# A change to a kernel

A Trainium2 kernel in raw Bass. Each change is traced through the code before it is run; then its result is given, and at the end why.

## The inputs

From the reference program:

~~~python
D_MODEL = 1024
BATCH = 1
SEQ = 1024
DEPTH = 2
CTX_LEN = 256
GRID_W = 64
HEAD_DIM = 64
GROUP_W = D_MODEL // 4
N_FOURIER_HEADS = GROUP_W // HEAD_DIM
N_Q_HEADS = GROUP_W // HEAD_DIM
N_KV_HEADS = 2
Q_PER_KV = N_Q_HEADS // N_KV_HEADS
KV_W = N_KV_HEADS * HEAD_DIM
WINDOW = 128
ATTN_BLOCK = 128
POOL_WINDOWS = (2, 4, 8, 16)
POOL_CH = GROUP_W // len(POOL_WINDOWS)
N_SGU_HEADS = 4
SGU_HEAD = GROUP_W // N_SGU_HEADS
SGU_CHUNK = 128
N_EXPERT_GROUPS = 4
EXPERTS_PER_GROUP = 8
N_EXPERTS = N_EXPERT_GROUPS * EXPERTS_PER_GROUP
TOP_K_FINE = 2
D_EXPERT = D_MODEL // 2
MOE_BLOCK = 128
ROPE_BASE = 10000.0
LN_EPS = 1e-6
NEG_INF = -1e30
RES_ALPHA = (2 * DEPTH) ** 0.25
INIT_BETA = (8 * DEPTH) ** -0.25
COL_FOURIER = 0
COL_Q = COL_FOURIER + GROUP_W
COL_K = COL_Q + N_Q_HEADS * HEAD_DIM
COL_V = COL_K + KV_W
COL_POOL = COL_V + KV_W
COL_U = COL_POOL + GROUP_W
COL_G = COL_U + GROUP_W
D_IN = COL_G + GROUP_W
kernel_name = 'hybrid_parallel_heads_flow_backbone'
def setup_inputs(seed: int = 0) -> dict:
    key = jax.random.key(seed)
    ks = jax.random.split(key, 24)
    f32 = jnp.float32
    L, D = DEPTH, D_MODEL
    def nrm(k, shape, fan_in, gain=1.0):
        return jax.random.normal(k, shape, f32) * (gain * fan_in ** -0.5)
    def std(k, shape, s=1.0):
        return jax.random.normal(k, shape, f32) * s
    return {
        'x': std(ks[0], (BATCH, SEQ, D)),
        'c': std(ks[1], (BATCH, D)),
        'ctx': std(ks[2], (BATCH, CTX_LEN, D)),
        'c_ctx': std(ks[3], (D,)),
        'w_ada': nrm(ks[4], (L, D, 6 * D), D, 0.5),
        'b_ada': std(ks[5], (L, 6 * D), 0.02),
        'w_in': nrm(ks[6], (L, D, D_IN), D),
        'w_fourier': nrm(ks[7], (L, GROUP_W, GROUP_W), GROUP_W),
        'attn_sink': std(ks[8], (L, N_Q_HEADS)),
        'w_pool': nrm(ks[9], (L, len(POOL_WINDOWS), POOL_CH, POOL_CH), POOL_CH),
        'pool_scale': 1.0 + std(ks[10], (L, GROUP_W), 0.1),
        'w_sgu': nrm(ks[11], (L, N_SGU_HEADS, SGU_CHUNK, SGU_CHUNK), SGU_CHUNK),
        'b_sgu': 1.0 + std(ks[12], (L, N_SGU_HEADS, SGU_CHUNK), 0.1),
        'w_out': nrm(ks[13], (L, D, D), D, INIT_BETA),
        'ln1_g': 1.0 + std(ks[14], (L, D), 0.1),
        'ln1_b': std(ks[15], (L, D), 0.02),
        'w_router_group': nrm(ks[16], (L, D, N_EXPERT_GROUPS), D),
        'w_router_expert': nrm(ks[17], (L, D, N_EXPERT_GROUPS, EXPERTS_PER_GROUP), D),
        'w_exp_gate': nrm(ks[18], (L, N_EXPERTS, D, D_EXPERT), D),
        'w_exp_up': nrm(ks[19], (L, N_EXPERTS, D, D_EXPERT), D),
        'w_exp_down': nrm(ks[20], (L, N_EXPERTS, D_EXPERT, D), D_EXPERT, INIT_BETA),
        'ln2_g': 1.0 + std(ks[21], (L, D), 0.1),
        'ln2_b': std(ks[22], (L, D), 0.02),
    }
def setup_inputs(seed=0):
    import zlib
    import numpy as np
    out = dict(_drawn_inputs(seed))
    spreads = {}
    factors = {'ctx': 8.0,
     'c_ctx': 4.513,
     'b_ada': 5.105,
     'attn_sink': 52.038,
     'pool_scale': 7.255,
     'b_sgu': 8.0}
    for name, (base, spread) in spreads.items():
        noise = np.random.default_rng([zlib.crc32(name.encode()), seed]).standard_normal(out[name].shape)
        drawn = base * np.exp(spread * noise) if base else spread * noise
        out[name] = jnp.asarray(drawn.astype(out[name].dtype))
    for name, factor in factors.items():
        out[name] = (out[name] * factor).astype(out[name].dtype)
    return out
~~~

## The kernel

This version passes the check below. Parts that the changes do not touch are left out, as marked.

~~~python
from contextlib import ExitStack
import numpy as np
import concourse.bass as bass
from concourse import mybir
F32 = mybir.dt.float32
I32 = mybir.dt.int32
ALU = mybir.AluOpType
ACT = mybir.ActivationFunctionType
AX = mybir.AxisListType.X
P = 128
D = 1024
KT = D // P
DEPTH = 2
LAYERS = DEPTH
SEQ, CTX = 1024, 256
LT, CT = SEQ // P, CTX // P
NT = LT + CT
HD = 64
NH, NKV = 4, 2
GW = D // 4
C_F, C_Q, C_K, C_V, C_P, C_U = 0, 256, 512, 640, 768, 1024
D_IN = 1536
DE = D // 2
# ... lines 24 to 29 left out
NBT = (NSLOTMAX + 4 + 7) // 8 * 8
# ... lines 31 to 48 left out
def constant_tables():
# ... lines 50 to 65 left out
    before = np.where(r[None, :] >= r[:, None], 0, NEG)
    after = np.where(r[None, :] <= r[:, None], 0, NEG)
    masks = [(full, after), (before, after), (before, full)]
    k[:, K_MASK:K_EDGE] = np.concatenate([np.concatenate(m, 1) for m in masks], 1)
    for g, w in enumerate((2, 4, 8, 16)):
# ... lines 71 to 101 left out
        self.sem, self.n, self.base = sem, 0, 0
# ... lines 103 to 114 left out
def over(ap, n):
    return ap.unsqueeze(ap.ndim).to_broadcast(list(ap.shape) + [n])
def across(ap, n):
    return ap.unsqueeze(1).to_broadcast([ap.shape[0], n] + list(ap.shape[1:]))
# ... lines 119 to 128 left out
    def sem(name):
        taken.append(nc.alloc_semaphore(name + suffix))
        return taken[-1]
# ... lines 132 to 153 left out
def modulation(nc, g):
    a = g.a
    NC = 6 * D // 512
    with ExitStack() as ctx:
        sb = lambda n, s, dt=F32: ctx.enter_context(nc.sbuf_tensor(n, s, dt))
        sem = semaphores(nc, ctx, "")
        NW = 4
        w = [sb(f"ada_w{i}", [P, KT, 512]) for i in range(NW)]
        cond = sb("cond", [P, 2, KT])
        act_c = sb("cond_silu", [P, KT, 2])
        row = sb("ada_row", [2, DEPTH, 6 * D])
        ps = [ctx.enter_context(nc.psum_tensor(f"ada_ps{i}", [P, 512], F32)) for i in range(NW)]
        c_in, k_in, x_in, b_in = sem("c_in"), sem("consts_in"), sem("x_in"), sem("bias_in")
        w_in = [sem(f"ada_w_in{i}") for i in range(NW)]
# ... lines 168 to 170 left out
        with nc.Block() as block:
            @block.sync
            def _(sp):
                sp.dma_start(cond[:, 0, :], a["c"].rearrange("a (p k) -> p (a k)", k=KT)).then_inc(c_in, 16)
                sp.dma_start(cond[:, 1, :], a["c_ctx"].rearrange("(p k) -> p k", k=KT)).then_inc(c_in, 16)
                for s in range(2):
                    sp.dma_start(row[s:s + 1, :, :], a["b_ada"].rearrange("(a l) n -> a l n", a=1)).then_inc(b_in, 16)
                for l in range(DEPTH):
                    wl = a["w_ada"][l].rearrange("(p k) n -> p k n", k=KT)
                    with loop(nc, sp, 0, NC // NW) as i:
                        for c in range(NW):
                            sp.wait_ge(w_used, i * NW + l * NC + c + 1)
                            sp.dma_start(w[c][:, :, :], wl[:, :, bass.ds(i * (NW * 512) + c * 512, 512)]).then_inc(w_in[c], 16)
# ... lines 184 to 190 left out
            def _(act):
                act.wait_ge(c_in, 32)
                nc.scalar.activation(act_c[:, :, :].rearrange("p k s -> p s k"), cond[:, :, :], ACT.Silu).then_inc(silu_done, 1)
                for l in range(DEPTH):
                    act.wait_ge(ps_free, NW + NC * (l + 1))
                    act.dma_start(g.mods[l], row[:, l, :]).then_inc(stored, 16)
                    act.wait_ge(stored, 16 * (l + 1))
                    for s in range(2):
                        for h in range(2):
                            act.dma_start(g.cols[:, l, s, h, :],
                                          g.mods[l, s, h * D:(h + 1) * D].rearrange("(p k) -> p k", k=KT)).then_inc(cols_in, 16)
            @block.tensor
            def _(pe):
                pe.nop().then_inc(w_used, NW)
                pe.wait_ge(silu_done, 1)
                with loop(nc, pe, 0, CHUNKS // NW) as i:
                    for c in range(NW):
                        pe.wait_ge(w_in[c], i * 16 + 16)
                        pe.wait_ge(ps_free, i * NW + c + 1)
                        for k in range(KT):
                            for j in range(4):
                                mm = nc.tensor.matmul(ps[c][32 * j:32 * j + 2, 0:P], act_c[:, k, :],
                                                      w[c][:, k, j * P:(j + 1) * P], start=k == 0, stop=k == KT - 1)
# ... lines 214 to 229 left out
def combine(nc, v, s, g, t, ya, yb, g2, lng, lnb, r, used, dst):
# ... lines 231 to 236 left out
    nc.vector.tensor_tensor(ya, ya, g2, ALU.mult).then_inc(s.sem, s.up())
# ... lines 238 to 245 left out
def take_wait(pool, waited):
    pool.nop().then_inc(waited, 1)
def gather_experts(nc, pool, g, t, q, idx, ya, yb, landed, copied, waited):
    nc.gpsimd.tensor_copy(idx[q][:, :], g.pos[:, bass.ds(t, 1), :].rearrange("p a k -> p (a k)")).then_inc(copied, 1)
    pool.wait_ge(copied, t + 1)
    take_wait(pool, waited)
    pool.indirect_dma_start(ya[q][:, :], None, g.y[:, :], bass.IndirectOffsetOnAxis(ap=idx[q][:, 0:1], axis=0)).then_inc(landed[q], 16)
    pool.indirect_dma_start(yb[q][:, :], None, g.y[:, :], bass.IndirectOffsetOnAxis(ap=idx[q][:, 1:2], axis=0)).then_inc(landed[q], 16)
def project(nc, g, m, l):
    a = g.a
    with ExitStack() as ctx:
        sb = lambda n, s, dt=F32: ctx.enter_context(nc.sbuf_tensor(f"{n}_{l}", s, dt))
        sem = semaphores(nc, ctx, f"_proj{l}")
        psum = lambda n, s: ctx.enter_context(nc.psum_tensor(f"{n}_{l}", s, F32))
        w = sb("w_in", [P, KT, D_IN])
        if not l:
            zeros, zeros_set, y_zeroed = sb("zeros", [P, D]), sem("zeros_set"), sem("y_zeroed")
        hT = [sb(f"hT{i}", [P, KT, P]) for i in range(2)]
        xn = [sb(f"xn{i}", [P, D]) for i in range(2)]
        if l:
            yb = [sb(f"yb{i}", [P, D]) for i in range(2)]
            idx = [sb(f"idx{i}", [P, 2], I32) for i in range(2)]
            waited = sem("waited")
            g2 = sb("g2", [P, 2, D])
            ln2 = sb("ln2", [P, 2, D])
        x_norm, v_norm = Norm(sb, sem, "x_norm", D), Norm(sb, sem, "v_norm", GW)
        if l:
# ... lines 273 to 279 stand in the diff
        v_step = sem("v_step")
        if l:
            landed = [sem(f"y_landed{i}") for i in range(2)]
# ... lines 283 to 288 stand in the diff
                if steps:
                    steps.enter(i, per)
                for q in range(2):
                    body(i * 2 + q, q)
            if steps:
                steps.leave(LOOP)
            for t in range(2 * LOOP, NT):
                body(t, t % 2)
# ... lines 297 to 313 stand in the diff
                    nc.gpsimd.memset(zeros[:, :], 0.0).then_inc(zeros_set, 1)
                for lo, hi in ((0, PAD), (PAD + SEQ, PL + PAD), (PW - PAD, PW)):
                    nc.gpsimd.memset(m.pT[:, :, lo:hi], 0.0).then_inc(zero, 1)
                for lo in (0, P + SEQ):
                    nc.gpsimd.memset(m.kT[:, lo:lo + P], 0.0).then_inc(zero, 1)
                for b in (0, LT + 1):
                    nc.gpsimd.memset(m.v[:, b, :], 0.0).then_inc(zero, 1)
                if l:
                    fetch = lambda t, q: gather_experts(nc, pool, g, t, q, idx, xn, yb, landed, copied, waited)
                    fetch(0, 0)
# ... lines 324 to 339 left out
                pool.wait_ge(zero, 7)
            @block.vector
            def _(v):
                s = Steps(v_step)
                def normalise(t, q):
                    if l:
                        v.wait_ge(landed[q], (t - q) * 16 + 32)
                        if isinstance(t, int) and t == 0:
                            v.wait_ge(vec_ld, 64)
                        combine(nc, v, s, g, t, xn[q][:, :], yb[q][:, :], g2[:, stream(t), :], ln2[:, 0, :], ln2[:, 1, :],
# ... lines 350 to 353 left out
                def modulate(t, q):
                    v.wait_ge(turned, t + 1)
                    for k in range(4, KT):
                        i = nc.vector.tensor_scalar(hT[q][:, k, :], T[:, k, :], g.cols[:, l, stream(t), 1, k:k + 1],
                                                    g.cols[:, l, stream(t), 0, k:k + 1], ALU.mult, ALU.add)
                    i.then_inc(mod_v, 1)
                def step(t, q):
                    last = isinstance(t, int) and t == NT - 1
                    if not last:
                        modulate(t + 1, 1 - q)
# ... lines 364 to 367 left out
                    pdst = PAD if not stream(t) else PL + PAD - LT * P
                    if kv_only(t):
                        nc.vector.tensor_copy(m.kcT[:, at_tile(t, P, -LT * P)], C[:, 2, :]).then_inc(c_free, 1)
                    else:
                        nc.vector.tensor_copy(m.qT[:, :, at_tile(t)], C[:, 0:2, :])
                        nc.vector.tensor_copy(kdst[0][:, at_tile(t, P, kdst[1])], C[:, 2, :])
                        nc.vector.tensor_copy(m.pT[:, 0, at_tile(t, P, pdst)], C[:, 3, :]).then_inc(c_free, 1)
                        v.wait_ge(d_done, t + 1)
                        nc.vector.tensor_copy(m.pT[:, 1, at_tile(t, P, pdst)], Dk[:, :]).then_inc(d_free, 1)
                        v.wait_ge(a_free, t + 2)
# ... lines 378 to 385 stand in the diff
            @block.scalar
            def _(act):
                def modulate(t, q):
                    act.wait_ge(turned, t + 1)
                    for k in range(4):
                        i = nc.scalar.activation(hT[q][:, k, :], T[:, k, :], ACT.Identity,
                                                 bias=g.cols[:, l, stream(t), 0, k:k + 1], scale=g.cols[:, l, stream(t), 1, k:k + 1])
                    i.then_inc(mod_a, 1)
                def step(t, q):
                    if not (isinstance(t, int) and t == NT - 1):
                        modulate(t + 1, 1 - q)
# ... lines 397 to 408 left out
                modulate(0, 0)
                tiles(act, step)
            @block.tensor
            def _(pe):
                def turn(t, q):
                    pe.wait_ge(xn_ready, t + 1)
                    for k in range(KT):
                        i = nc.tensor.transpose(T[:, k, :], xn[q][:, k::KT], g.k[:, K_ID:K_ID + P])
                    i.then_inc(turned, 1)
                def run(out, lhsT, rhs):
                    for k in range(KT):
                        i = nc.tensor.matmul(out, lhsT(k), rhs(k), start=k == 0, stop=k == KT - 1)
                    return i
                def step(t, q):
                    pe.wait_ge(mod_a, t + 1)
                    pe.wait_ge(mod_v, t + 1)
                    if not (isinstance(t, int) and t == NT - 1):
                        turn(t + 1, 1 - q)
# ... lines 427 to 434 stand in the diff
                    pe.wait_ge(c_free, t + 1)
                    if not kv_only(t):
                        for j in range(2):
                            run(C[:, j, :], lambda k: w[:, k, C_Q + j * P:C_Q + (j + 1) * P], lambda k: h[:, k, :])
                    i = run(C[:, 2, :], lambda k: w[:, k, C_K:C_V], lambda k: h[:, k, :])
                    if not kv_only(t):
                        i = run(C[:, 3, :], lambda k: w[:, k, C_P:C_P + P], lambda k: h[:, k, :])
                    i.then_inc(c_done, 1)
                    if not kv_only(t):
# ... lines 444 to 450 stand in the diff
    ctx_out = l < DEPTH - 1
    R, RC = SEQ // P, CTX // P
    with ExitStack() as ctx:
        sb = lambda n, s, dt=F32: ctx.enter_context(nc.sbuf_tensor(f"{n}_{l}", s, dt))
        sem = semaphores(nc, ctx, f"_trans{l}")
        psum = lambda n, s: ctx.enter_context(nc.psum_tensor(f"{n}_{l}", s, F32))
        dft, dftc = sb("dft", [P, R, 4 * P]), sb("dft_ctx", [P, RC, 2 * P])
        rope = sb("rope", [P, 2, SEQ])
        wf = sb("w_fourier", [P, 2, GW])
        wc = sb("w_chan", [P, 2, 2, GW])
# ... lines 461 to 482 left out
        RUNS = [(t, n) for t in range(3) for n in range(2)]
        def qk(t, n):
            return m.qT[:, t, n * 512:n * 512 + 512] if t < 2 else m.kT[:, P + n * 512:P + n * 512 + 512]
        with nc.Block() as block:
# ... lines 487 to 498 left out
            def _(pool):
                nc.gpsimd.memset(wp[:, :, :], 0.0).then_inc(wpz, 1)
                pool.wait_ge(rope_in, 16)
                for i, (t, n) in enumerate(RUNS):
# ... lines 503 to 505 left out
            def _(v):
# ... lines 507 to 541 left out
                def halves(o, x, lo, hi, sh, rows, t):
                    for base, n in streams:
                        b0, b1 = base - lo, base + n + hi
# ... lines 545 to 573 left out
                for n, (st, c0, e0) in enumerate(ends):
# ... lines 575 to 577 left out
                for i, (t, n) in enumerate(RUNS):
# ... lines 579 to 588 left out
            def _(act):
                for i, (st, k1, h) in enumerate(jobs):
# ... lines 591 to 594 left out
                for i, (t, (c0, n)) in enumerate([(t, sp_) for t in range(2) for sp_ in spans]):
                    act.wait_ge(pl_mm, i + 1)
                    o = c0 + (PAD if c0 < SEQ else 3 * PAD)
                    nc.scalar.activation(m.pT[:, t, o:o + n], Dp[i % 4][:, 0:n], ACT.Copy, scale=psc[:, t:t + 1]).then_inc(pl_out, 1)
                for i, (h, (c0, n)) in enumerate([(h, sp_) for h in range(2) for sp_ in spans]):
                    act.wait_ge(four_mm, i + 1)
                    nc.scalar.activation(m.four[:, h, c0:c0 + n], M[i % 2][:, 0:n], ACT.Copy).then_inc(four_out, 1)
            @block.tensor
            def _(pe):
                pe.wait_ge(wf_in, 16)
                for h in range(2):
                    for c in range(2):
                        mm = nc.tensor.matmul(M[h][:, c * GW:(c + 1) * GW], g.k[:, (K_CD, K_SD)[c]:(K_CD, K_SD)[c] + P], wf[:, h, :],
# ... lines 608 to 616 stand in the diff
                    if i >= 4:
                        pe.wait_ge(dft_out, i - 3)
                    o = Dp[i % 4][:, 0:2 * P]
                    if st:
                        mm = nc.tensor.matmul(o, zc[:, k1, h * P:(h + 1) * P], dftc[:, k1, :], start=True, stop=True)
                    else:
                        parts = PARTS[k1]
                        for j, zi in enumerate(parts):
# ... lines 625 to 630 stand in the diff
                for i, (t, (c0, n)) in enumerate([(t, sp_) for t in range(2) for sp_ in spans]):
                    if i >= 4:
                        pe.wait_ge(pl_out, i - 3)
                    o = c0 + (PAD if c0 < SEQ else 3 * PAD)
                    nc.tensor.matmul(Dp[i % 4][:, 0:n], wp[:, t, :], pa[:, t, o:o + n], start=True, stop=True).then_inc(pl_mm, 1)
                pe.wait_ge(wc_done, 2)
                for i, (h, (c0, n)) in enumerate([(h, sp_) for h in range(2) for sp_ in spans]):
                    if i >= 2:
                        pe.wait_ge(four_out, i - 1)
                    for j in range(4):
# ... lines 641 to 644 left out
def attend(nc, g, m, l):
    a = g.a
    N = NT if l < DEPTH - 1 else LT
    BW = 3 * P
    KW = BW + CTX
    with ExitStack() as ctx:
        sb = lambda n, s, dt=F32: ctx.enter_context(nc.sbuf_tensor(f"{n}_{l}", s, dt))
        sem = semaphores(nc, ctx, f"_att{l}")
        psum = lambda n, s: ctx.enter_context(nc.psum_tensor(f"{n}_{l}", s, F32))
        wo = sb("w_out", [P, KT, D])
        wr = sb("w_router", [P, KT, NR])
        ws = sb("w_sguT", [P, NH, P])
        bs, sink = sb("b_sgu", [P, NH]), sb("sink", [P, NH])
        vec = sb("mod2", [P, 3, D])
        ln1 = sb("ln1", [P, 2, D])
        qs = [sb(f"q_head{i}", [P, NH, P]) for i in range(2)]
        pr = [sb(f"probs{i}", [P, 2, KW]) for i in range(2)]
        pT = sb("probsT", [P, 2, KW // P, P])
        nm, sums, sd, se = sb("neg_max", [P, NH]), sb("sums", [P, 2, NH]), sb("sink_diff", [P, NH]), sb("sink_exp", [P, NH])
        mx, mx2, den = sb("max_local", [P, 2]), sb("max_ctx", [P, 2]), sb("denominator", [P, NH])
        os = sb("heads_tok", [P, 2, GW])
        ys = [sb(f"mixT{i}", [P, KT, P]) for i in range(2)]
        hb = [sb(f"h2_{i}", [P, D]) for i in range(2)]
        hT = sb("h2T", [P, KT, P])
        S = psum("scores", [P, 2, 512])
        SC = psum("scores_ctx", [P, 2, CTX])
        T = [psum(f"turn{i}", [P, 4, P]) for i in range(2)]
        O = psum("head_out", [P, 2, GW])
        Y = psum("proj", [P, 2, 512])
# ... lines 674 to 680 stand in the diff
            sem(n) for n in ("o_turned", "o_free", "fp_ready", "q_ready", "y0_full", "y1_full", "y_used"))
        e.norm2_done, e.scaled2, e.h2_ready, e.h2a_full, e.h2b_full, e.h2T_ready, e.r_full = (
            sem(n) for n in ("norm2_done", "scaled2", "h2_ready", "h2a_full", "h2b_full", "h2T_ready", "r_full"))
        e.r_used, e.v_step, e.w_in, e.vec_in, e.small_in, e.vec_free, e.one_added = (
            sem(n) for n in ("r_used", "v_step", "w_in", "vec_in", "small_in", "vec_free", "one_added"))
        stored = [sem(f"h2_stored{i}") for i in range(2)]
        is_ctx = lambda t: isinstance(t, int) and t >= LT
        LOOP = (1, 3)
        def iterations(eng, body, steps=None, per=0):
            for t in range(2 * LOOP[0]):
# ... lines 691 to 694 left out
                for q in range(2):
                    body(i * 2 + q, q)
            if steps:
                steps.leave(LOOP[1] - LOOP[0])
            for t in range(2 * LOOP[1], N + 2):
                body(t, t % 2)
        att = lambda t: not isinstance(t, int) or t < N
        prj = lambda t: not isinstance(t, int) or 1 <= t <= N
        rtr = lambda t: not isinstance(t, int) or t >= 2
        known = lambda t, lo: not isinstance(t, int) or t >= lo
# ... lines 705 to 721 stand in the diff
                        sp.dma_start(g.h2[at_tile(t - 1), :], hb[1 - q][:, :]).then_inc(stored[1 - q], 16)
# ... lines 723 to 729 stand in the diff
            @block.gpsimd
            def _(pool):
                def add_one(s):
                    pool.wait_ge(e.vec_in, 80 if s == 0 else 128)
                    nc.gpsimd.tensor_scalar(vec[:, 2, :], vec[:, 2, :], 1.0, None, ALU.add).then_inc(e.one_added, 1)
                    pool.wait_ge(e.one_added, s + 1)
                def step(t, q):
                    if att(t + 1):
                        attention_part(t + 1, 1 - q)
                    if prj(t):
# ... lines 740 to 743 left out
                def gain_part(t):
                    x = g.x[:, bass.ds(t - 1, 1), :].rearrange("p a d -> p (a d)")
                    pool.wait_ge(e.norm1_done, t)
                    take_wait(pool, e.waited)
                    nc.gpsimd.tensor_tensor(x, x, ln1[:, 0, :], ALU.mult).then_inc(e.gained, 1)
                    pool.wait_ge(e.gained, t)
                    take_wait(pool, e.waited)
                    nc.gpsimd.tensor_tensor(x, x, ln1[:, 1, :], ALU.add).then_inc(e.x_ready, 1)
                def attention_part(t, q):
                    if known(t, 2):
                        pool.wait_ge(e.scored, t * 2 - 2)
                    for kv in range(NKV):
                        own_rows = g.k[:, K_KV + kv:K_KV + kv + 1].unsqueeze(2).to_broadcast([P, 2, P])
                        i = nc.gpsimd.tensor_tensor(qs[q][:, 2 * kv:2 * kv + 2, :], m.qT[:, :, at_tile(t)], own_rows, ALU.mult)
                    i.then_inc(e.q_ready, 1)
                    if known(t, 2):
# ... lines 760 to 763 left out
                def modulate_part(t, q):
# ... lines 765 to 768 left out
                    nc.gpsimd.tensor_tensor(h[:, :], h[:, :], vec[:, 2, :], ALU.mult).then_inc(e.scaled2, 1)
                    pool.wait_ge(e.scaled2, t)
                    nc.gpsimd.tensor_tensor(h[:, :], h[:, :], vec[:, 1, :], ALU.add).then_inc(e.h2_ready, 1)
# ... lines 772 to 778 left out
            def _(v):
                s = Steps(e.v_step)
                small = lambda i: i.then_inc(s.sem, s.up())
                def maxima(t, pair):
# ... lines 783 to 792 left out
                    if pair or known(t, 1):
# ... lines 794 to 799 left out
                    small(nc.vector.scalar_tensor_tensor(mx2[:, :], mx2[:, :], SCALE, sink[:, h], ALU.mult, ALU.max))
                    v.wait_ge(s.sem, s.at())
                    nc.vector.tensor_scalar(nm[:, h], mx2[:, :], -1.0, None, ALU.mult).then_inc(e.maxed, 1)
                    nc.vector.tensor_tensor(sd[:, h], sink[:, h], mx2[:, :], ALU.subtract).then_inc(e.maxed, 1)
                def heads(t, q):
                    if known(t, 1):
                        v.wait_ge(e.o_turned, t)
                    v.wait_ge(e.expd, t * 2 + 2)
                    small(nc.vector.tensor_tensor(den[:, :], sums[:, 1, :], se[:, :], ALU.add))
                    v.wait_ge(s.sem, s.at())
                    if not is_ctx(t):
                        small(nc.vector.tensor_tensor(den[:, :], den[:, :], sums[:, 0, :], ALU.add))
                        v.wait_ge(s.sem, s.at())
# ... lines 813 to 818 stand in the diff
                    v.wait_ge(s.sem, s.at())
                    small(nc.vector.tensor_tensor(os[:, 1, :], os[:, 1, :], m.u[:, bass.ds(t, 1), :].rearrange("p a c -> p (a c)"), ALU.mult))
                    nc.vector.tensor_tensor(r4(os[:, 0, :]), r4(O[:, 0, :]), over(den[:, :], HD), ALU.mult).then_inc(e.o_ready, 1)
                def step(t, q):
                    if att(t):
                        maxima(t, 0)
                    if rtr(t):
                        v.wait_ge(e.h2a_full, t - 1)
                        if known(t, 3):
                            v.wait_ge(e.r_full, t - 2)
# ... lines 829 to 833 left out
                    if prj(t):
                        u, h = t - 1, hb[1 - q]
                        x = g.x[:, bass.ds(t - 1, 1), :].rearrange("p a d -> p (a d)")
                        if isinstance(t, int) and t in (1, LT + 1):
                            v.wait_ge(e.vec_in, 80 if t == 1 else 128)
                        if known(t, 3):
                            v.wait_ge(stored[1 - q], (t - 1 - (1 - q)) * 8)
                            v.wait_ge(e.h2b_full, t - 2)
                        v.wait_ge(e.y1_full, t)
                        nc.vector.tensor_tensor(h[:, :], Y[:, :, :].rearrange("p a n -> p (a n)"), vec[:, 0, :], ALU.mult).then_inc(e.y_used, 1)
                        v.wait_ge(e.y_used, t)
                        small(nc.vector.scalar_tensor_tensor(x, x, ALPHA, h[:, :], ALU.mult, ALU.add))
                        v.wait_ge(s.sem, s.at())
                        rows_norm(nc, v, s, x, x, n1, u).then_inc(e.norm1_done, 1)
                    if att(t):
                        heads(t, q)
# ... lines 850 to 856 stand in the diff
                def exps(t, pair):
                    act.wait_ge(e.maxed, t * 4 + pair * 2 + 2)
                    if known(t, 1):
                        act.wait_ge(e.pt_full, t * 6 + 3 * pair - 3)
                        if pair == 0:
                            act.wait_ge(e.o_ready, t)
                    for i in range(2):
                        h = 2 * pair + i
                        if not is_ctx(t):
                            nc.scalar.activation(pr[pair][:, i, 0:BW], S[:, i, 0:BW], ACT.Exp, bias=nm[:, h:h + 1], scale=SCALE,
# ... lines 867 to 870 left out
                def copy_turned(t, pair):
                    flat = pT[:, :, :, :].rearrange("p a j n -> p (a j) n")
                    if pair or known(t, 1):
# ... lines 874 to 879 left out
                    for j in range(3):
                        lo, hi = 4 * j, min(4 * j + 4, 10)
                        act.wait_ge(e.pt_full, t * 6 + pair * 3 + j + 1)
                        nc.scalar.activation(flat[:, lo:hi, :], T[(1 + pair + j) % 2][:, 0:hi - lo, :], ACT.Copy).then_inc(e.pt_free, 1)
                def step(t, q):
                    if prj(t):
                        act.wait_ge(e.o_turned, t)
                        if known(t, 3):
# ... lines 888 to 900 left out
            def _(pe):
                ident = g.k[:, K_ID:K_ID + P]
                def scores(t, q, pair):
                    if pair or known(t, 1):
# ... lines 905 to 912 left out
                def turn_probs(t, pair):
# ... lines 914 to 916 left out
                    for j, group in enumerate(blocks):
# ... lines 918 to 931 left out
                        for n, b in enumerate(group):
                            tr = nc.tensor.transpose(T[(1 + pair + j) % 2][:, n, :], flat[:, b * P:(b + 1) * P], ident)
                        tr.then_inc(e.pt_full, 3 if is_ctx(t) else 1)
                def values(t, pair):
                    pe.wait_ge(e.pt_free, t * 6 + 3 * pair + 3)
                    if pair == 0 and known(t, 1):
# ... lines 938 to 946 left out
                def gate(t):
                    sg = m.sg[:, bass.ds(t, 1), :].rearrange("p a c -> p (a c)")
                    if known(t, 1):
# ... lines 950 to 952 left out
                    for h in range(NH):
                        nc.tensor.matmul(O[:, 1, h * HD:(h + 1) * HD], ws[:, h, :], sg[:, h * HD:(h + 1) * HD], start=True, stop=True)
                def project_half(t, q, half):
                    if half == 0:
                        pe.wait_ge(e.o_free, t)
                        pe.wait_ge(e.fp_ready, t)
                        if known(t, 2):
                            pe.wait_ge(e.y_used, t - 1)
                    for j, k in enumerate((2, 3, 6, 7, 0, 1, 4, 5)):
                        mm = nc.tensor.matmul(Y[:, half, :], ys[1 - q][:, j, :], wo[:, k, half * 512:(half + 1) * 512], start=j == 0, stop=j == KT - 1)
                    mm.then_inc((e.y0_full, e.y1_full)[half], 1)
                def step(t, q):
                    if att(t):
                        pe.wait_ge(e.q_ready, t + 1)
                        scores(t, q, 0)
                    if prj(t):
                        pe.wait_ge(e.o_ready, t)
                        pe.wait_ge(e.pt_free, t * 6)
                        for j in range(4):
# ... lines 972 to 977 stand in the diff
                        for j in range(4):
                            tr = nc.tensor.transpose(T[1][:, j, :], hb[q][:, j * P:(j + 1) * P], ident)
                        tr.then_inc(e.h2a_full, 1)
                        if prj(t):
                            pe.wait_ge(e.o_free, t)
                        for j in range(4):
                            tr = nc.tensor.transpose(T[0][:, j, :], hb[q][:, (j + 4) * P:(j + 5) * P], ident)
                        tr.then_inc(e.h2b_full, 1)
                    if att(t):
                        turn_probs(t, 0)
                        scores(t, q, 1)
                    if rtr(t):
                        pe.wait_ge(e.h2T_ready, t * 2 - 2)
                        pe.wait_ge(e.o_ready, t if att(t) else N)
                        if known(t, 3):
                            pe.wait_ge(e.r_used, t - 2)
                        for k in range(KT):
                            mm = nc.tensor.matmul(R, hT[:, k, :], wr[:, k, :], start=k == 0, stop=k == KT - 1)
                        mm.then_inc(e.r_full, 1)
# ... lines 997 to 1008 stand in the diff
    N = NT if l < DEPTH - 1 else LT
    NB_MAX = N * P * 2 // P + NE
    NB_MIN = N * P * 2 // P
    CB = N * P // P
    with ExitStack() as ctx:
        sb = lambda n, s, dt=F32: ctx.enter_context(nc.sbuf_tensor(f"{n}_{l}", s, dt))
        sem = semaphores(nc, ctx, f"_moe{l}")
        psum = lambda n, s: ctx.enter_context(nc.psum_tensor(f"{n}_{l}", s, F32))
        G, E = g.logits[:, 0:N, 0:NG], g.logits[:, 0:N, NG:NR].rearrange("p t (g e) -> p t g e", g=NG)
        gtop, gdiff, gexp, gsum = sb("group_top", [P, N]), sb("group_diff", [P, N, NG]), sb("group_exp", [P, N, NG]), sb("group_sum", [P, N])
        gtie, goh = sb("group_tie", [P, N]), sb("group_hot", [P, N, NG])
        masked, sel = sb("masked", [P, N, NG, EPG]), sb("fine_logits", [P, N, EPG])
        top = [sb(f"fine_top{k}", [P, N]) for k in range(2)]
        tie, eoh = sb("fine_tie", [P, N]), [sb(f"fine_hot{k}", [P, N, EPG]) for k in range(2)]
        ediff, eexp, esum = sb("fine_diff", [P, N]), sb("fine_exp", [P, N]), sb("fine_sum", [P, N])
        hot = [sb(f"expert_hot{k}", [P, N, NG, EPG]) for k in range(2)]
        both = sb("expert_both", [P, N, NE])
        tot = sb("running_total", [P, N, NE])
# ... lines 1027 to 1033 left out
        slot, posf = sb("slot_all", [P, N, NE]), sb("slot_f", [P, N, 2])
        zero = sb("zero_slots", [P, NBT], I32)
        waited = sem("waited")
        wg, wu, wd = ([sb(f"{n}{i}", [P, KT, DE] if n != "w_down" else [P, JT, D]) for i in range(2)] for n in ("w_gate", "w_up", "w_down"))
        idx = [sb(f"rows_idx{i}", [P, 1], I32) for i in range(2)]
        xg = [sb(f"rows{i}", [P, D]) for i in range(2)]
        xT = sb("rowsT", [P, KT, P])
        silu, hid = sb("silu", [P, 2, P]), sb("hidT", [P, JT, P])
        yo = [sb(f"y_out{i}", [P, D]) for i in range(2)]
        T = psum("rows_turned", [P, KT, P])
        H = [psum(f"gate_up{i}", [P, 4, P]) for i in range(2)]
        Y = psum("down", [P, 2, 512])
        before, total = psum("tokens_before", [P, N * NE]), psum("tile_total", [P, N * NE])
        zeroed, slots_zero = sem("zeroed"), sem("slots_zero")
        v_step, exp_in, exp_out, hot_ready, counted = sem("v_step"), sem("exp_in"), sem("exp_out"), sem("hot_ready"), sem("counted")
        table_ready, pos_ready, scattered = sem("table_ready"), sem("pos_ready"), sem("scattered")
# ... lines 1050 to 1057 left out
            begun = eng.value_load(tab[0:1, NBT + 1:NBT + 2], min_val=NB_MIN // 2, max_val=(NB_MAX + 1) // 2)
            with loop(nc, eng, 0, full) as i:
                for q in range(2):
                    body(i, q)
            with eng.If_lt(eng.to_reg(full), eng.to_reg(begun)):
                body(full, 0)
            return full, begun
        with nc.Block() as block:
            @block.sync
            def _(sp):
# ... lines 1068 to 1073 stand in the diff
                        sp.dma_start(w[q][:, :, :], src).then_inc(s[q], 16)
                    sp.wait_ge(y_full, b * 2 + 2)
                    src = a["w_exp_down"][l][bass.ds(e, 1)].rearrange("a (j p) n -> p (a j) n", p=P)
                    sp.dma_start(wd[q][:, :, :], src).then_inc(d_in[q], 16)
                blocks(sp, weights)
            @block.gpsimd
            def _(pool):
                nc.gpsimd.memset(zero[:, :], 0).then_inc(zeroed, 1)
                pool.wait_ge(zeroed, 1)
                pool.dma_start(g.slots[l].rearrange("(p n) a -> p (n a)", p=P), zero[:, :]).then_inc(slots_zero, 16)
                pool.wait_ge(slots_zero, 16)
                pool.wait_ge(pos_ready, 2)
                for t in range(N):
                    for k in range(2):
                        pool.indirect_dma_start(g.slots[l][:, :], bass.IndirectOffsetOnAxis(ap=g.pos[:, t, k:k + 1], axis=0),
                                                g.ids[:, t:t + 1], None).then_inc(scattered, 16)
                pool.wait_ge(scattered, 16 * 2 * N)
                def fetch(b, i, q):
                    pool.dma_start(idx[q][:, :], g.slots[l][at_tile(b), :]).then_inc(idx_in[q], 16)
                    pool.wait_ge(idx_in[q], i * 16 + 16)
                    take_wait(pool, waited)
# ... lines 1095 to 1107 left out
            def _(v):
# ... lines 1109 to 1112 left out
                weight = lambda c, n: across(g.k[:, c:c + n], N)
# ... lines 1114 to 1151 left out
                r = lambda x: x[:, :].rearrange("p (t e) -> p t e", t=N)
# ... lines 1153 to 1155 left out
                for t in range(1, N):
                    step(tt(tot[:, t, :], tot[:, t, :], tot[:, t - 1, :], ALU.add))
                    done()
                step(sts(cmp_n[:, :, :], across(g.k[:, K_IOTA:K_IOTA + CB], NE), float(P), over(tot[:, N - 1, :], CB), ALU.mult, ALU.is_lt))
# ... lines 1160 to 1182 left out
                step(tt(slot[:, 1:N, :], r(before)[:, 1:N, :], tot[:, 0:N - 1, :], ALU.add))
                done()
                step(sts(slot[:, :, :], across(start[:, :], N), float(P), slot[:, :, :], ALU.mult, ALU.add))
# ... lines 1186 to 1192 left out
                for k in range(2):
                    nc.vector.tensor_copy(g.pos[:, 0:N, k], posf[:, :, k]).then_inc(pos_ready, 1)
# ... lines 1195 to 1200 left out
                step(nc.vector.reciprocal(g.gate[:, 0:N, 0], gsum[:, :]))
                done()
                step(tt(g.gate[:, 0:N, 1], g.gate[:, 0:N, 0], eexp[:, :], ALU.mult))
# ... lines 1204 to 1239 left out
            def _(pe):
# ... lines 1241 to 1247 left out
                def turn(b, i, q):
                    pe.wait_ge(rows_in[q], i * 16 + 16)
                    for k in range(KT):
                        tr = nc.tensor.transpose(T[:, k, :], xg[q][:, k::KT], g.k[:, K_ID:K_ID + P])
                    tr.then_inc(turned, 1)
                def expert(i, q):
# ... lines 1254 to 1256 left out
                    for j in range(JT):
                        pe.wait_ge(hid_done, b * 4 + j + 1)
                        for w, o in ((wg, 0), (wu, 1)):
                            if j == 0 and o == 1:
                                pe.wait_ge(u_in[q], i * 16 + 16)
                            for k in range(KT):
                                mm = nc.tensor.matmul(H[j % 2][:, o, :], w[q][:, k, j * P:(j + 1) * P], xT[:, k, :], start=k == 0, stop=k == KT - 1)
# ... lines 1264 to 1274 left out
def finish(nc, g):
    l = DEPTH - 1
    with ExitStack() as ctx:
        sb = lambda n, s, dt=F32: ctx.enter_context(nc.sbuf_tensor(f"{n}_end", s, dt))
        sem = semaphores(nc, ctx, "_end")
        ya, yb = ([sb(f"y{c}{i}", [P, D]) for i in range(2)] for c in "ab")
        idx = [sb(f"idx{i}", [P, 2], I32) for i in range(2)]
        g2, ln2 = sb("g2", [P, D]), sb("ln2", [P, 2, D])
        waited = sem("waited")
        c_norm = Norm(sb, sem, "c_norm", D)
        vec_ld, copied, used, v_step, x_ready = sem("vec_ld"), sem("idx_copied"), sem("y_used"), sem("v_step"), sem("x_ready")
        landed, stored = [sem(f"y_landed{i}") for i in range(2)], sem("x_stored")
        with nc.Block() as block:
            @block.sync
            def _(sp):
                sp.dma_start(g2[:, :], g.mods[l, 0:1, 5 * D:6 * D].to_broadcast([P, D])).then_inc(vec_ld, 16)
                for j, n in enumerate(("ln2_g", "ln2_b")):
                    sp.dma_start(ln2[:, j, :], g.a[n][l:l + 1, :].to_broadcast([P, D])).then_inc(vec_ld, 16)
                for t in range(LT):
                    sp.wait_ge(x_ready, t + 1)
# ... lines 1295 to 1297 left out
            def _(pool):
                for t in range(2):
                    gather_experts(nc, pool, g, t, t, idx, ya, yb, landed, copied, waited)
                for t in range(LT):
                    norm_power(nc, pool, g, c_norm, t)
                    if t + 2 < LT:
                        pool.wait_ge(x_ready, t + 1)
                        gather_experts(nc, pool, g, t + 2, t % 2, idx, ya, yb, landed, copied, waited)
            @block.vector
            def _(v):
                s = Steps(v_step)
                v.wait_ge(vec_ld, 48)
                for t in range(LT):
                    q = t % 2
                    v.wait_ge(landed[q], (t // 2) * 32 + 32)
                    combine(nc, v, s, g, t, ya[q][:, :], yb[q][:, :], g2[:, :], ln2[:, 0, :], ln2[:, 1, :],
                            c_norm, used, None).then_inc(x_ready, 1)
def build(nc, a, out):
    g = Core()
    with ExitStack() as ctx:
# ... lines 1318 to 1320 left out
        g.x = sb("x_res", [P, NT, D])
        g.k = sb("consts", [P, K_N])
        g.cols = sb("mod_cols", [P, DEPTH, 2, 2, KT])
# ... lines 1324 to 1327 left out
        g.mods = nc.dram_tensor("mods", [DEPTH, 2, 6 * D], F32).ap()
        g.h2 = nc.dram_tensor("h2_rows", [NT * P, D], F32).ap()
        g.slots = [nc.dram_tensor(f"slot_token{l}", [NBT * P, 1], I32).ap() for l in range(DEPTH)]
        g.y = nc.dram_tensor("expert_rows", [(NSLOTMAX + 1) * P, D], F32).ap()
# ... lines 1332 to 1352 left out
_INS = ("x", "c", "ctx", "c_ctx", "w_ada", "b_ada", "w_in", "w_fourier", "attn_sink", "w_pool", "pool_scale", "w_sgu",
        "b_sgu", "w_out", "ln1_g", "ln1_b", "w_router_group", "w_router_expert", "w_exp_gate", "w_exp_up",
        "w_exp_down", "ln2_g", "ln2_b")
def kernel(**inputs):
# ... lines 1357 to 1361 left out
    w = given["w_in"]
    q = w[:, :, C_Q:C_K].reshape(DEPTH, D, 2, 2, HD).transpose(0, 1, 3, 2, 4).reshape(DEPTH, D, GW)
    given["w_in"] = np.concatenate([w[:, :, :C_Q], q, w[:, :, C_K:]], 2)
    given["b_sgu"] = given["b_sgu"].transpose(0, 2, 1)
# ... lines 1366 to 1372 left out
    out = nc.dram_tensor("out", (1, SEQ, D), F32, kind="ExternalOutput").ap()
# ... lines 1374 to 1376 left out
~~~

## The check

Each version is built for the chip and then run in the instruction-level simulator with its race detector on. The run must end, and the outputs must be finite and agree with the reference within bounds. A version can fail by a data race, a semaphore race, a deadlock, NaN or inf, wrong values, a read of memory that it has not written, or a refusal by the build. The simulator fills memory that was never written with NaN and refuses most reads of bytes that still belong to an earlier tile.

## Change 1, to the kernel above

~~~diff
--- before.py
+++ after.py
@@ -273,7 +273,7 @@
             c_norm = Norm(sb, sem, "c_norm", D)
         T = psum("turned", [P, KT, P])
         A, B, C, Dk = psum("bankA", [P, 512]), psum("bankB", [P, 512]), psum("bankC", [P, 4, P]), psum("bankD", [P, P])
-        w_ld, vec_ld, zero = sem("w_ld"), sem("vec_ld"), sem("zeroed")
+        ug_ld, w_ld, vec_ld, zero = sem("ug_ld"), sem("w_ld"), sem("vec_ld"), sem("zeroed")
         xn_ready, turned, mod_a, mod_v = sem("xn_ready"), sem("x_turned"), sem("mod_act"), sem("mod_dve")
         a_done, b_done, c_done, d_done = sem("a_done"), sem("b_done"), sem("c_done"), sem("d_done")
         a_free, b_free, c_free, d_free = sem("a_free"), sem("b_free"), sem("c_free"), sem("d_free")
@@ -283,6 +283,7 @@
             copied, used = sem("idx_copied"), sem("y_used")
         kv_only = lambda t: l > 0 and isinstance(t, int) and t >= LT
         stream = lambda t: 1 if isinstance(t, int) and t >= LT else 0
+        W_PARTS = ((C_U, D_IN), (C_F, C_Q), (C_Q, C_U))
         LOOP = 3
         def tiles(eng, body, steps=None, per=0):
             with loop(nc, eng, 0, LOOP) as i:
@@ -297,17 +298,20 @@
         with nc.Block() as block:
             @block.sync
             def _(sp):
-                sp.dma_start(w[:, :, :], a["w_in"][l].rearrange("(p k) n -> p k n", k=KT)).then_inc(w_ld, 16)
+                if l:
+                    for s in range(2):
+                        sp.dma_start(g2[:, s, :], g.mods[l - 1, s:s + 1, 5 * D:6 * D].to_broadcast([P, D])).then_inc(vec_ld, 16)
+                    for j, n in enumerate(("ln2_g", "ln2_b")):
+                        sp.dma_start(ln2[:, j, :], a[n][l - 1:l, :].to_broadcast([P, D])).then_inc(vec_ld, 16)
+                    sp.wait_ge(landed[0], 32)
+                wl = a["w_in"][l].rearrange("(p k) n -> p k n", k=KT)
+                for lo, hi in W_PARTS:
+                    sp.dma_start(w[:, :, lo:hi], wl[:, :, lo:hi]).then_inc(ug_ld if lo == C_U else w_ld, 16)
                 if not l:
                     sp.wait_ge(zeros_set, 1)
                     sp.dma_start(g.y[FEWEST * P:, :].rearrange("(b p) d -> p b d", p=P),
                                  across(zeros[:, :], NSLOTMAX + 1 - FEWEST)).then_inc(y_zeroed, 16)
                     sp.wait_ge(y_zeroed, 16)
-                if l:
-                    for s in range(2):
-                        sp.dma_start(g2[:, s, :], g.mods[l - 1, s:s + 1, 5 * D:6 * D].to_broadcast([P, D])).then_inc(vec_ld, 16)
-                    for j, n in enumerate(("ln2_g", "ln2_b")):
-                        sp.dma_start(ln2[:, j, :], a[n][l - 1:l, :].to_broadcast([P, D])).then_inc(vec_ld, 16)
             @block.gpsimd
             def _(pool):
                 if not l:
@@ -378,8 +382,8 @@
                         sg = m.sg[:, bass.ds(t, 1), :].rearrange("p a c -> p (a c)")
                         rows_norm(nc, v, s, sg, sg, v_norm, t).then_inc(s.sem, s.up())
                 normalise(0, 0)
+                modulate(0, 0)
                 normalise(1, 1)
-                modulate(0, 0)
                 nc.vector.engine_nop().then_inc(c_free, 1)
                 nc.vector.engine_nop().then_inc(d_free, 1)
                 tiles(v, step, s, 24 if l else 8)
@@ -427,8 +431,10 @@
                     h = hT[q]
                     if not kv_only(t):
                         pe.wait_ge(a_free, t + 1)
+                        pe.wait_ge(ug_ld, 16)
                         run(A[:, :], lambda k: h[:, k, :], lambda k: w[:, k, C_U:D_IN]).then_inc(a_done, 1)
                     pe.wait_ge(b_free, t + 1)
+                    pe.wait_ge(w_ld, 32)
                     if not kv_only(t):
                         run(B[:, 0:GW], lambda k: h[:, k, :], lambda k: w[:, k, C_F:C_Q])
                     run(B[:, GW:GW + P], lambda k: h[:, k, :], lambda k: w[:, k, C_V:C_P]).then_inc(b_done, 1)
@@ -444,7 +450,6 @@
                         pe.wait_ge(d_free, t + 1)
                         run(Dk[:, :], lambda k: w[:, k, C_P + P:C_U], lambda k: h[:, k, :]).then_inc(d_done, 1)
                 turn(0, 0)
-                pe.wait_ge(w_ld, 16)
                 tiles(pe, step)
 def transform(nc, g, m, l):
     a = g.a
@@ -608,9 +613,12 @@
                                               start=True, stop=True)
                 mm.then_inc(wc_mm, 1)
                 pe.nop().then_inc(rot_free, 2)
-                for i, (t, n) in enumerate(RUNS):
+                def rotate(i):
+                    t, n = RUNS[i]
                     pe.wait_ge(rot_free, i + 1)
                     nc.tensor.matmul(M[2 + i % 2][:, :], g.k[:, K_ROT:K_ROT + P], qk(t, n), start=True, stop=True).then_inc(rot_mm, 1)
+                rotate(0)
+                rotate(1)
                 pe.wait_ge(dft_in, 32)
                 pe.wait_ge(z_done, 2)
                 for i, (st, k1, h) in enumerate(jobs):
@@ -625,6 +633,8 @@
                             mm = nc.tensor.matmul(o, z[:, zi, h * P:(h + 1) * P], dft[:, k1, 2 * P * j:2 * P * (j + 1)],
                                                   start=j == 0, stop=j == len(parts) - 1)
                     mm.then_inc(dft_mm, 1)
+                for i in range(2, len(RUNS)):
+                    rotate(i)
                 pe.wait_ge(pooled, 4 if ctx_out else 2)
                 pe.wait_ge(pool_in, 80)
                 pe.wait_ge(dft_out, len(jobs))
@@ -674,7 +684,8 @@
         R = O[:, 0, 0:NR]
         n1, n2 = Norm(sb, sem, "norm1", D), Norm(sb, sem, "norm2", D)
         e = Core()
-        e.norm1_done, e.gained, e.x_ready, e.waited = (sem(n) for n in ("norm1_done", "gained", "x_ready", "waited"))
+        e.norm1_done, e.gained, e.x_ready, e.waited, e.sink_in = (
+            sem(n) for n in ("norm1_done", "gained", "x_ready", "waited", "sink_in"))
         e.scored, e.maxed, e.expd, e.pt_full, e.pt_free, e.pv_done, e.o_ready = (
             sem(n) for n in ("scored", "maxed", "expd", "pt_full", "pt_free", "pv_done", "o_ready"))
         e.o_turned, e.o_free, e.fp_ready, e.q_ready, e.y0_full, e.y1_full, e.y_used = (
@@ -705,17 +716,18 @@
         with nc.Block() as block:
             @block.sync
             def _(sp):
+                def vectors(s):
+                    for j, c in enumerate((2, 3, 4)):
+                        sp.dma_start(vec[:, j, :], g.mods[l, s:s + 1, c * D:(c + 1) * D].to_broadcast([P, D])).then_inc(e.vec_in, 16)
+                sp.dma_start(sink[:, :], a["attn_sink"][l:l + 1, :].to_broadcast([P, NH])).then_inc(e.sink_in, 16)
+                sp.dma_start(bs[:, :], a["b_sgu"][l]).then_inc(e.small_in, 16)
                 sp.dma_start(ws[:, :, :], a["w_sgu"][l]).then_inc(e.small_in, 16)
-                sp.dma_start(bs[:, :], a["b_sgu"][l]).then_inc(e.small_in, 16)
-                sp.dma_start(sink[:, :], a["attn_sink"][l:l + 1, :].to_broadcast([P, NH])).then_inc(e.small_in, 16)
+                vectors(0)
                 sp.dma_start(wr[:, :, 0:NG], a["w_router_group"][l].rearrange("(k p) n -> p k n", p=P)).then_inc(e.small_in, 16)
                 sp.dma_start(wr[:, :, NG:NR], a["w_router_expert"][l].rearrange("(k p) g n -> p k (g n)", p=P)).then_inc(e.small_in, 16)
                 sp.dma_start(wo[:, :, :], a["w_out"][l].rearrange("(k p) n -> p k n", p=P)).then_inc(e.w_in, 16)
                 for j, n in enumerate(("ln1_g", "ln1_b")):
                     sp.dma_start(ln1[:, j, :], a[n][l:l + 1, :].to_broadcast([P, D])).then_inc(e.vec_in, 16)
-                def vectors(s):
-                    for j, c in enumerate((2, 3, 4)):
-                        sp.dma_start(vec[:, j, :], g.mods[l, s:s + 1, c * D:(c + 1) * D].to_broadcast([P, D])).then_inc(e.vec_in, 16)
                 def step(t, q):
                     if prj(t):
                         sp.wait_ge(e.h2_ready, t)
@@ -723,7 +735,6 @@
                         if isinstance(t, int) and t == LT and N > LT:
                             sp.wait_ge(e.vec_free, 1)
                             vectors(1)
-                vectors(0)
                 iterations(sp, step)
                 for i in range(2):
                     sp.wait_ge(stored[i], 16 * N // 2)
@@ -813,6 +824,8 @@
                     small(nc.vector.reciprocal(den[:, :], den[:, :]))
                     v.wait_ge(s.sem, s.at())
                     v.wait_ge(e.pv_done, t * 2 + 2)
+                    if not known(t, 1):
+                        v.wait_ge(e.small_in, 64)
                     b = over(bs[:, :], HD)
                     r4 = lambda x: x.rearrange("p (h c) -> p h c", h=NH)
                     small(nc.vector.tensor_tensor(r4(os[:, 1, :]), r4(O[:, 1, :]), b, ALU.add))
@@ -850,7 +863,7 @@
                     if prj(t):
                         v.wait_ge(e.x_ready, t)
                         rows_norm(nc, v, s, x, h[:, :], n2, u).then_inc(e.norm2_done, 1)
-                v.wait_ge(e.small_in, 80)
+                v.wait_ge(e.sink_in, 16)
                 iterations(v, step, s, PER_B)
             @block.scalar
             def _(act):
@@ -972,6 +985,8 @@
                             tr = nc.tensor.transpose(T[0][:, j, :], os[:, j // 2, j % 2 * P:(j % 2 + 1) * P], ident)
                         tr.then_inc(e.o_turned, 1)
                     if prj(t):
+                        if not known(t, 2):
+                            pe.wait_ge(e.w_in, 16)
                         project_half(t, q, 0)
                     if rtr(t):
                         pe.wait_ge(e.h2_ready, t - 1)
@@ -997,12 +1012,12 @@
                     if prj(t):
                         project_half(t, q, 1)
                     if att(t):
+                        if not known(t, 1):
+                            pe.wait_ge(e.small_in, 64)
                         gate(t)
                         values(t, 0)
                         turn_probs(t, 1)
                         values(t, 1)
-                pe.wait_ge(e.small_in, 80)
-                pe.wait_ge(e.w_in, 16)
                 iterations(pe, step)
 def route_and_experts(nc, g, l):
     a = g.a
@@ -1068,6 +1083,8 @@
                 def weights(i, q):
                     b = i * 2 + q
                     e = sp.value_load(tab[0:1, bass.ds(b, 1)], min_val=0, max_val=NE - 1)
+                    if q:
+                        sp.wait_ge(scattered, 16 * 2 * N)
                     sp.wait_ge(h_full, b * 4 + 4)
                     for w, n, s in ((wg, "w_exp_gate", g_in), (wu, "w_exp_up", u_in)):
                         src = a[n][l][bass.ds(e, 1)].rearrange("a (p k) n -> p (a k) n", k=KT)
~~~

### Trace

1. Hunks, in diff order.
 a. `project`: new semaphore `ug_ld`, new `W_PARTS`.
 b. `project` sync: one load of `w` becomes three column loads; at l=1 the `g2`/`ln2` loads move in front and `sp.wait_ge(landed[0], 32)` is added.
 c. `project` vector: `modulate(0, 0)` moves ahead of `normalise(1, 1)`.
 d. `project` tensor: waits on `ug_ld` and `w_ld` move into `step`; the wait before `tiles` goes.
 e. `transform` tensor: rotations 0 and 1 stay, 2 to 5 move behind the DFT jobs; banks M[2], M[3], semaphores `rot_free`, `rot_mm`.
 f. `attend`: new `sink_in`; `small_in` total falls to 64; `vectors(0)` issued earlier.
 g. `attend` vector and tensor: head waits replaced by waits at first use.
 h. `route_and_experts` sync: `if q: sp.wait_ge(scattered, 16 * 2 * N)`.

2. Load totals of hunks b and d. `W_PARTS` is (1024,1536), (0,256), (256,1024), which covers 0..1536 with no overlap. The first load raises `ug_ld` to 16; the other two raise `w_ld` to 32. The PE waits for exactly these full totals. The Trainium skill says that an intermediate DMA count does not tell which bytes landed, and 32 of 32 is not intermediate. Readers: A reads `C_U:D_IN`, after `ug_ld`. B reads 0..256 and 640..768, C reads 256..512, 512..640 and 768..896, Dk reads 896..1024; all follow `w_ld` 32 on the PE queue. With `kv_only(t)` the `ug_ld` wait is skipped together with its reader. The waits repeat in the loop with constants on semaphores that only rise, so later trips go through at once.

3. The new `sp.wait_ge(landed[0], 32)`. At l=0 the branch is skipped, where `landed` does not exist. At l=1, `fetch(0, 0)` posts two gathers of 16 each to `landed[0]`. Can a later gather supply part of the 32? Tile 2 reuses xn[0] and yb[0], and the vector consumes tile 0 only after its own wait for 32: `(t - q) * 16 + 32` gives 32 for t=0, 64 for t=2. The lines placing the later fetches are left out, but the vector's identical threshold has always required that discipline. Can the wait cycle? Printed before the fetch are only memsets, and `gather_experts` waits for `copied`, its own increment. The four `vec_ld` loads are issued ahead of the sync wait, so `vec_ld` 64 remains reachable. No cycle follows.

4. Hunk c: is `turned` reachable before `normalise(1, 1)`? The PE runs `turn(0, 0)` first, waiting `xn_ready` 1; tile 0's normalisation is issued complete on the vector before `modulate`. The PE's `turn(1, 1)` waits `mod_a` 1 and `mod_v` 1, then `xn_ready` 2, which comes from tile 1 afterwards. ScalarE's `modulate(0, 0)` waits for the same `turned` 1. T is 8 x 128 fp32, 4 KiB, so ScalarE takes k 0..3 in one bank and VectorE k 4..7 in the next: no bank collision, which the Trainium skill's PSUM page would make an error. hT[0] has no earlier reader. `modulate` raises `mod_v`, not `s`, so the step counts at loop entry are the same.

5. Hunk e: do the reordered rotations make a cycle? `pe.nop().then_inc(rot_free, 2)` allows rotation 0 (needs 1) and 1 (needs 2). Then the PE waits `dft_in` 32 and `z_done` 2, runs the jobs, and only then rotation 2, which needs `rot_free` 3 after run 0 is consumed. The vector's `RUNS` loop would stop at run 2 meanwhile. This is fatal only if `z_done` or `dft_out` comes after that loop on the vector. In the printed order the vector's `RUNS` loop is the last loop before the scalar block, behind `halves` and `ends`; the line raising `z_done` is left out. The jobs' drain opens the scalar block, ahead of anything about pooling, and the scalar queue has no rotation loop. The pool's `RUNS` loop follows the `wp` memset, which serves the later pooling matmuls. `pooled` is waited for after all rotations, so even a `pooled` late on the vector is reachable.

6. Hazards of rotation data. Rotation i writes M[2 + i % 2]; rotation 2 reuses M[2] under `rot_free` 3 and rotation 5 reuses M[3] under 6. The jobs use Dp, and the Fourier result uses M[0] and M[1], so moving rotations past the jobs meets no shared bank tensor. Each rotation reads its own run of q or k; its consumer still waits the same `rot_mm` index, since order among rotations is preserved. The next phase begins after this `Block`, whose last rotation still precedes the PE's remaining work.

7. Hunk f counts. `small_in` receives `bs`, `ws` and two `wr` parts: 64. `sink_in` receives 16. `vec_in` receives 48 from `vectors(0)` plus 32 from `ln1`: 80, matching both waits for 80; `vectors(1)` gives 128 after `vec_free`. The moved definition precedes both its calls.

8. Hunk g first uses. `sink` is read in `maxima`, after `sink_in` 16 at the vector's start. `bs` is read in `heads`; at t=0 `not known(0, 1)` is true and the vector waits 64 before `r4(O[:, 1, :])` plus `b`. `ws` is read in `gate(0)`, directly behind the PE's wait for 64. `wr` is read first at t=2, later on that PE queue. `wo` is read first in `project_half(1, 1, 0)`: t=1 is a static integer from `range(2 * LOOP[0])`, `known(1, 2)` is false, so the PE waits `w_in` 16. At a loop-register t the guards are false and no wait is needed any more. `ln1` is read by the pool after `norm1_done`, which follows the vector's `vec_in` 80 at t=1. None of the sync loads of these waits hangs on PE or vector progress.

9. Hunk h. `scattered` gets 2N increments of 16: 320 for N=10, 256 for N=8; the sync wait is for that total, so it cannot be met early. It sits on odd blocks only, before `h_full`. Could the pool's scatter need the second block's weights? It waits `slots_zero` and `pos_ready` 2, and the vector's routing writes `pos` ahead of any expert work. The scatter never waits for sync's weight loads, and the pool already waits the same total. This only delays a load.

10. Space: no new tiles, two more semaphores in separate phases. Nothing printed leaves a new reader without its wait. The riskiest new arrangement is the split rotation sequence: it is closed by `rotate(0)`, `rotate(1)` matching the two initial `rot_free` credits, and by the vector's `RUNS` loop standing last, with a small remainder on the hidden `z_done` line. The forecast is a pass.

Verdict before the run: it passes the check (chance of passing: 88 in 100).

### Result

The version passed the check.

## Why change 1 passed

A near version failed with a semaphore race:

~~~text
SemaphoreRace: PE (I-1151) waits for semaphore $108 w_ld_proj0 >= 16, which can be met by SP (I-636) (incremented it to 16) and also by SP (I-638) (incremented it to 48): on hardware the wait may pass after either.
~~~

From that version to this one:

~~~diff
--- before.py
+++ after.py
@@ -274,5 +274,5 @@
         T = psum("turned", [P, KT, P])
         A, B, C, Dk = psum("bankA", [P, 512]), psum("bankB", [P, 512]), psum("bankC", [P, 4, P]), psum("bankD", [P, P])
-        w_ld, vec_ld, zero = sem("w_ld"), sem("vec_ld"), sem("zeroed")
+        ug_ld, w_ld, vec_ld, zero = sem("ug_ld"), sem("w_ld"), sem("vec_ld"), sem("zeroed")
         xn_ready, turned, mod_a, mod_v = sem("xn_ready"), sem("x_turned"), sem("mod_act"), sem("mod_dve")
         a_done, b_done, c_done, d_done = sem("a_done"), sem("b_done"), sem("c_done"), sem("d_done")
@@ -307,5 +307,5 @@
                 wl = a["w_in"][l].rearrange("(p k) n -> p k n", k=KT)
                 for lo, hi in W_PARTS:
-                    sp.dma_start(w[:, :, lo:hi], wl[:, :, lo:hi]).then_inc(w_ld, 16)
+                    sp.dma_start(w[:, :, lo:hi], wl[:, :, lo:hi]).then_inc(ug_ld if lo == C_U else w_ld, 16)
                 if not l:
                     sp.wait_ge(zeros_set, 1)
@@ -432,8 +432,8 @@
                     if not kv_only(t):
                         pe.wait_ge(a_free, t + 1)
-                        pe.wait_ge(w_ld, 16)
+                        pe.wait_ge(ug_ld, 16)
                         run(A[:, :], lambda k: h[:, k, :], lambda k: w[:, k, C_U:D_IN]).then_inc(a_done, 1)
                     pe.wait_ge(b_free, t + 1)
-                    pe.wait_ge(w_ld, 48)
+                    pe.wait_ge(w_ld, 32)
                     if not kv_only(t):
                         run(B[:, 0:GW], lambda k: h[:, k, :], lambda k: w[:, k, C_F:C_Q])
~~~

The likeliest place to break was the split load of `w`. Three loads in flight raise semaphores, and the PE starts A as soon as the `C_U` columns have landed.

In the near version all three loads raised `w_ld`, and the PE waited for `w_ld` 16 before A and 48 before B. The message shows the first wait: `w_ld_proj0 >= 16` can be met by I-636, which brought it to 16, and by I-638, which brought it to 48. Nothing on the sync queue holds one load back until another has landed. The Trainium skill's DMA page says that two DMAs in flight on one semaphore can fill each other's count, and that the order of completion is not the order of issue. So 16 did not show that the `C_U` columns were in place, and A could have read them too early.

The passing version gives that load its own semaphore, `ug_ld if lo == C_U else w_ld`. `pe.wait_ge(ug_ld, 16)` is then the full total of one load, and `pe.wait_ge(w_ld, 32)` the full total of the other two, so no partial count is waited for. The rule comes from the message and the DMA page.

On a chip. No chip run of this version is shown, and a pass in the simulator leaves that open.

The trace in hindsight. Step 2 decided it: it recounted both totals and noted that "32 of 32 is not intermediate", since the PE waits for 32 of 32 on `w_ld` and 16 of 16 on `ug_ld`. Step 5 rested on the left-out line that raises `z_done`, step 3 on the left-out placing of later fetches, and step 9 on left-out vector lines; the pass settles for the simulator that none of these deadlocks or races. The final weighing put the rotation split ahead of the load split as the riskiest place, while the near version's fault lay in the load split that step 2 had closed.

To carry over. When one DMA is split into several so that a consumer can start early, check that every wait is for the full total of its semaphore, or that each increment it does not count is ordered after the wait or after the increments it counts; a part that is waited for alone without such an order needs a semaphore of its own.
